# A change to a kernel

A Trainium2 kernel in raw Bass. Each change is traced through the code before it is run; then its result is given, and at the end why.

## The inputs

From the reference program:

~~~python
D_MODEL = 1024
BATCH = 1
SEQ = 512
DEPTH = 2
GRID_W = 64
CTX_LEN = 256
N_MIXERS = 2
HEAD_DIM = 64
N_Q_HEADS = D_MODEL // HEAD_DIM
N_KV_HEADS = N_Q_HEADS // 4
GQA_GROUP = N_Q_HEADS // N_KV_HEADS
Q_DIM = N_Q_HEADS * HEAD_DIM
KV_DIM = N_KV_HEADS * HEAD_DIM
WINDOW = 128
ATTN_BLOCK = 128
ROPE_THETA = 10000.0
ROPE_AXIS_DIM = HEAD_DIM // 2
CONV_WIDTH = 3
D_FF_DENSE = 2816
N_EXPERTS = 8
TOP_K = 2
D_FF_EXPERT = 3584
MOE_BLOCK = 128
LN_EPS = 1e-5
MASK_VALUE = -1e30
DEEPNORM_ALPHA = (2 * DEPTH) ** 0.25
DEEPNORM_BETA = (8 * DEPTH) ** -0.25
N_ATTN_LAYERS = (DEPTH + N_MIXERS - 1) // N_MIXERS
N_CONV_LAYERS = DEPTH // N_MIXERS
N_DENSE_LAYERS = (DEPTH + 1) // 2
N_MOE_LAYERS = DEPTH // 2
kernel_name = 'hybrid_window_gqa_shortconv_moe_dit'
_drawn_inputs = setup_inputs
def setup_inputs(seed: int = 0) -> dict:
    key = jax.random.key(seed)
    ks = jax.random.split(key, 22)
    D = D_MODEL
    def nrm(k, shape, scale):
        return jax.random.normal(k, shape, jnp.float32) * scale
    return {
        'x': nrm(ks[0], (BATCH, SEQ, D), 1.0),
        'c': nrm(ks[1], (BATCH, D), 1.0),
        'ctx': nrm(ks[2], (BATCH, CTX_LEN, D), 1.0),
        'c_ctx': nrm(ks[3], (D,), 1.0),
        'w_mod': nrm(ks[4], (DEPTH, D, 6 * D), 0.5 * D ** -0.5),
        'b_mod': nrm(ks[5], (DEPTH, 6 * D), 0.01),
        'ln_g': 1.0 + nrm(ks[6], (DEPTH, 2, D), 0.02),
        'ln_b': nrm(ks[7], (DEPTH, 2, D), 0.02),
        'attn_w_qkv': nrm(ks[8], (N_ATTN_LAYERS, D, Q_DIM + 2 * KV_DIM), D ** -0.5),
        'attn_w_o': nrm(ks[9], (N_ATTN_LAYERS, Q_DIM, D), Q_DIM ** -0.5 * DEEPNORM_BETA),
        'attn_sink': nrm(ks[10], (N_ATTN_LAYERS, N_Q_HEADS), 0.5),
        'conv_w_in': nrm(ks[11], (N_CONV_LAYERS, D, 3 * D), D ** -0.5),
        'conv_w': nrm(ks[12], (N_CONV_LAYERS, CONV_WIDTH, D), CONV_WIDTH ** -0.5),
        'conv_w_out': nrm(ks[13], (N_CONV_LAYERS, D, D), D ** -0.5 * DEEPNORM_BETA),
        'ffn_w1': nrm(ks[14], (N_DENSE_LAYERS, D, D_FF_DENSE), D ** -0.5),
        'ffn_w3': nrm(ks[15], (N_DENSE_LAYERS, D, D_FF_DENSE), D ** -0.5),
        'ffn_w2': nrm(ks[16], (N_DENSE_LAYERS, D_FF_DENSE, D), D_FF_DENSE ** -0.5 * DEEPNORM_BETA),
        'moe_router': nrm(ks[17], (N_MOE_LAYERS, D, N_EXPERTS), D ** -0.5),
        'moe_w1': nrm(ks[18], (N_MOE_LAYERS, N_EXPERTS, D, D_FF_EXPERT), D ** -0.5),
        'moe_w3': nrm(ks[19], (N_MOE_LAYERS, N_EXPERTS, D, D_FF_EXPERT), D ** -0.5),
        'moe_w2': nrm(ks[20], (N_MOE_LAYERS, N_EXPERTS, D_FF_EXPERT, D), D_FF_EXPERT ** -0.5 * DEEPNORM_BETA),
    }
def setup_inputs(seed=0):
    import zlib
    import numpy as np
    out = dict(_drawn_inputs(seed))
    spreads = {}
    factors = {'ctx': 6.689, 'c_ctx': 3.238, 'b_mod': 6.411, 'attn_sink': 64.0}
    for name, (base, spread) in spreads.items():
        noise = np.random.default_rng([zlib.crc32(name.encode()), seed]).standard_normal(out[name].shape)
        drawn = base * np.exp(spread * noise) if base else spread * noise
        out[name] = __import__('jax').numpy.asarray(drawn.astype(out[name].dtype))
    for name, factor in factors.items():
        out[name] = (out[name] * factor).astype(out[name].dtype)
    return out
~~~

## The kernel

This version passes the check below. Parts that the changes do not touch are left out, as marked.

~~~python
from contextlib import ExitStack, contextmanager
import concourse.bass as bass
from concourse import mybir
F32 = mybir.dt.float32
F32R = mybir.dt.float32r
I32 = mybir.dt.int32
U32 = mybir.dt.uint32
ALU = mybir.AluOpType
ACT = mybir.ActivationFunctionType
AX = mybir.AxisListType
P = 128
D = 1024
# ... lines 13 to 15 left out
HD = 64
# ... lines 17 to 19 left out
NE = 8
# ... lines 21 to 67 left out
RC = {"ones": (0, 128), "upper": (128, 256), "iota": (256, 264), "base": (264, 272)}
N_RC = 272
class Turns:
# ... lines 71 to 75 left out
        for i, per in self.levels:
# ... lines 77 to 85 left out
    def counted(self, i, per):
        before = dict(self.at)
# ... lines 88 to 95 left out
    def loop(self, eng, count, per, start=0):
        before = dict(self.at)
# ... lines 98 to 107 left out
def program(nc, small, xT_in, ctxT_in, rope, maskin, rconst, lnrow, w_mod, w_pre, w_moe, out):
    with ExitStack() as ctx:
# ... lines 110 to 192 left out
        HT = put("ht", [P, 4, D], F32, o_al)
        XTH = put("xth", [P, KD, CAP], F32R, o_xz)
        XTL = put("xtl", [P, KD, CAP], F32R, o_xz + 8192)
        XR = put("xr", [P, 4, D], F32, r2)
# ... lines 197 to 208 left out
        RT = put("rt", [P, N_RC], F32, r2 + 45088)
# ... lines 210 to 227 left out
        MM = put("mm", [P, 4, NE], F32, o + 1760)
# ... lines 229 to 262 left out
        PS = ctx.enter_context(nc.psum_tensor("ps", [P, 8, 512], F32))
        xg_d = nc.dram_tensor("dispatched_x", [N_ROWS, D], F32).ap()
# ... lines 265 to 294 left out
        mask_ready, pos_full, gate_in, gate_exp = map(sem, ("choice_ready", "pos_full", "gate_in", "gate_exp"))
        wra_ready, wsum_ready, spread_full, ht_ready, xr_ready = map(sem, (
            "router_scaled", "router_sums", "affine_rows_full", "ht_ready", "xr_ready"))
        tr_full, tr_free = sem("rows_full"), sem("rows_free")
        dest_ready, routed, back_ready = sem("dest_ready"), sem("routed"), sem("gather_rows_ready")
        piece_read = [sem(f"piece_read_{n}") for n in ("up_first", "up_second", "down_first", "down_second")]
        zero_ready, zeroed, scattered = sem("zero_ready"), sem("zeroed"), sem("scattered")
# ... lines 302 to 322 left out
        ones = RT[:, 0:P]
        upper = RT[:, P:2 * P]
# ... lines 325 to 488 left out
        def attention_pe(pe, second_done):
            pe.wait_ge(rope_done, 8)
            pe.wait_ge(kv_ready, 3)
            def scores(s):
# ... lines 493 to 496 left out
                def part(f, c, n, keys):
                    rows_ = slice(HD * f, HD * f + HD)
                    at = score_at(s, f, c)
                    return pe.matmul(PSF[:, at:at + BLK * n], Q[rows_, j, b * BLK:(b + 1) * BLK], keys[rows_],
                                     start=True, stop=True, skip_group_check=True)
# ... lines 502 to 515 left out
            def row_sums(t):
                pe.wait_ge(rs_ready, t + 1)
                for q in range(2):
                    for f in range(2):
                        h = batch_cols(t).start + 2 * q + f
                        ins = pe.matmul(PSF[HD * f:HD * f + HD, ROWS_AT + q * BLK:ROWS_AT + (q + 1) * BLK],
                                        RS[:, h:h + 1].to_broadcast([P, HD]), ident, start=True, stop=True,
                                        skip_group_check=True, tile_position=(0, HD * f))
# ... lines 524 to 531 left out
            def values(p, chunks):
                b, kp, n = p // 8, p % 8 // 4, n_keys(p)
                for c in chunks:
                    for f in range(2):
# ... lines 536 to 538 left out
                        ins = pe.matmul(PS[HD * f:HD * f + HD, 7, (p % 2) * BLK:(p % 2 + 1) * BLK], v,
                                        PTS[p % 2][:, n * f + c, :], start=(c == 0), stop=(c == n - 1),
                                        skip_group_check=True, tile_position=(0, HD * f))
# ... lines 542 to 660 left out
        def _(pool):
# ... lines 662 to 700 left out
            for i in range(4):
                pool.wait_ge(ht_ready, i + 1)
                for c in range(2):
                    pool.indirect_dma_start(xg_d[:, :], bass.IndirectOffsetOnAxis(ap=DI[:, c, i:i + 1], axis=0),
                                            HT[:, i, :], None).then_inc(scattered, 16)
# ... lines 706 to 741 left out
        def _(act):
# ... lines 743 to 941 left out
            for i in range(4):
                act.wait_ge(tr_full, i + 1)
                act.activation(XR[:, i, :].rearrange("p (b n) -> p b n", b=2), PS[:, 2 + 2 * (i % 2):4 + 2 * (i % 2), :],
                               ACT.Identity, bias=SHIFTS[:, i:i + 1], scale=RSTD[:, i:i + 1]).then_inc(tr_free, 1)
# ... lines 946 to 1033 left out
        def _(dve):
# ... lines 1035 to 1357 left out
                    if name == "dn2":
                        coefs(2, 1, 1, 0, 1)
                    if name == "co":
                        coefs(3, 2, 1, 3, 4)
                        router_weights()
                    gate = modcol(layer, 2 if name in ("o", "co") else 5)
                    lastpart = name in NORMS
                    tiles = DOWN6 if name == "dn1" else [[2 * j, 2 * j + 1] for j in range(4)]
                    dve.wait_ge(mod_free, mf[0])
                    if name in ("dn0", "co"):
                        dve.wait_ge(xz_ready, 2 * KD if name == "dn0" else 4 * KD)
                    for j, h in enumerate(svs):
                        if j + 1 < ns or not lastpart:
                            nx = svs[(j + 1) % ns]
                            split(nx, nx)
                        if name in ("o", "dn2") and j + 2 == ns:
                            split(1, 1)
                        if lastpart and j + 1 == ns:
                            if name == "co":
                                low_part(0)
                                low_part(1)
                            else:
                                last_unit(NORMS[name], gate)
                                mf[0] += 1
                                continue
                            dve.wait_ge(half_done, 1)
                        else:
                            done(h)
                        for k in tiles[j]:
                            bank = k % 4
                            if lastpart and k == KD - 1:
                                done(h)
                            ins = residual(k, PS[:, bank, :], gate)
                            if lastpart:
                                nz[0] += 1
                                ins.then_inc(z_ready, 1)
                                dve.wait_ge(z_ready, nz[0])
                                if k % 2:
                                    dve.sem_inc(pair_free[bank // 2], 1)
                                if k < KD - 2:
                                    sums(k, NORMS[name])
                                else:
                                    ns_[0] += 1
                            else:
                                step(ins)
                                if k % 2:
                                    dve.sem_inc(pair_free[bank // 2], 1)
                        if name == "co" and j == 0:
                            mod_batch(N_MODB - 1)
                    if name == "co":
                        last_norm()
            def by_token(a):
                return a.rearrange("p (b o) -> p b o", o=1).to_broadcast([P, NBLK, NE])
            def by_expert(a):
                return a.rearrange("p (o e) -> p o e", o=1).to_broadcast([P, NBLK, NE])
            dve.wait_ge(shift_ready, 5)
            dve.tensor_tensor(LG[:], zl[:, :, 0:NE], by_token(RSTD[:]), ALU.mult)
            step(dve.tensor_tensor(PB[:], by_expert(CSB[:, 0:NE]), by_token(SHIFTS[:]), ALU.mult))
            step(dve.tensor_tensor(PB[:], PB[:], by_expert(CSB[:, NE:2 * NE]), ALU.add))
            step(dve.tensor_tensor(LG[:], LG[:], PB[:], ALU.add))
            for i in range(4):
                ins = dve.max(MX[:, i, :], LG[:, i, :])
            step(ins)
            for i in range(4):
                ins = dve.max_index(IX[:, i, :], MX[:, i, :], LG[:, i, :])
            step(ins)
            step(dve.tensor_copy(IXF[:], IX[:, :, 0:2]))
            dve.wait_ge(rc_in, 16)
            for c in range(2):
                ins = dve.tensor_tensor(OH[:, c], by_expert(RT[:, 256:264]), IXF[:, :, c:c + 1].to_broadcast([P, NBLK, NE]),
                                        ALU.is_equal)
            step(ins)
            dve.tensor_copy(RI[:, 0:1], RT[:, 256 + NO_KIND:257 + NO_KIND])
            dve.tensor_tensor(MM[:], OH[:, 0], OH[:, 1], ALU.add).then_inc(mask_ready, 1)
            dve.tensor_tensor(DD[:, 0, :], MX[:, :, 1], MX[:, :, 0], ALU.subtract).then_inc(gate_in, 1)
            def affine_tile(dst, i, first, second):
                src = XR[:, i, :].rearrange("p (b n) -> p b n", b=2)
                d = dst[:, i, :].rearrange("p (b n) -> p b n", b=2)
                step(dve.tensor_tensor(d, src, PS[:, first:first + 2, :], ALU.mult))
                return dve.tensor_tensor(d, d, PS[:, second:second + 2, :], ALU.add)
# ... lines 1438 to 1445 stand in the diff
            step(dve.tensor_tensor_scan(OV[:, 1, :], RT[:, 0:8], OV[:, 0, :], 0.0, ALU.mult, ALU.add))
            step(dve.tensor_scalar(ADJ[:], OV[:, 1, :], float(CAP), float((NE - 2) * CAP), ALU.mult, ALU.add))
            dve.tensor_scalar(PT1[:].rearrange("p t e -> p (t e)"), PS[:, 2, 0:32], float(CAP), None, ALU.is_ge)
            dve.tensor_scalar(INP[:].rearrange("p t e -> p (t e)"), PS[:, 2, 0:32], float(P), None, ALU.is_ge)
            step(dve.tensor_tensor(ADJ[:], ADJ[:], RT[:, 264:272], ALU.subtract))
            dve.tensor_tensor(PB[:], PS[:, 2, 0:4 * NE].rearrange("p (b e) -> p b e", b=NBLK), by_expert(RT[:, 264:272]),
                              ALU.add)
            step(dve.tensor_tensor(PT1[:], PT1[:], by_expert(ADJ[:]), ALU.mult))
            step(dve.tensor_tensor(PB[:], PB[:], PT1[:], ALU.add))
            for c in range(2):
                ins = dve.tensor_tensor(OP[:, c], OH[:, c], PB[:], ALU.mult)
# ... lines 1457 to 1462 stand in the diff
            for x in range(MAX_OVER):
                step(dve.tensor_scalar(OV[:, 2, :], OV[:, 1, :], float(x), None, ALU.is_le))
                step(dve.tensor_reduce(RF[:, 8 + x:9 + x], OV[:, 2, :], AX.X, ALU.add))
            counts = RF[:, 0:8]
            iota = RT[:, 256:264]
            dve.tensor_scalar(PIECED[:], counts, float(P), None, ALU.is_gt)
            dve.tensor_scalar(BEFORE[:], counts, float(P + PIECE), None, ALU.is_gt)
            step(dve.tensor_scalar(PIECE_ADD[:], iota, float(PIECE_AREA - CAP), float(PIECE_ROWS - P), ALU.mult, ALU.add))
            step(dve.scalar_tensor_tensor(out=PIECE_ADD[:], in0=BEFORE[:], scalar=float(PIECE), in1=PIECE_ADD[:],
                                          op0=ALU.mult, op1=ALU.add))
            step(dve.tensor_tensor(BEFORE[:], BEFORE[:], PIECED[:], ALU.add))
            step(dve.scalar_tensor_tensor(out=PIECED[:], in0=counts, scalar=float(P + PIECE_MAX), in1=PIECED[:],
                                          op0=ALU.is_le, op1=ALU.mult))
            step(dve.scalar_tensor_tensor(out=counts, in0=counts, scalar=float(P + PIECE_MAX), in1=BEFORE[:],
                                          op0=ALU.is_gt, op1=ALU.add))
            dve.tensor_copy(RI[:, 1:13], RF[:, 0:12])
            step(dve.tensor_tensor_scan(BEFORE[:], RT[:, 0:8], PIECED[:], 0.0, ALU.mult, ALU.add))
            dve.tensor_tensor(TTF[:], PIECED[:].rearrange("p (e o) -> p e o", o=1).to_broadcast([P, NE, GROUPS]),
                              iota[:, 0:GROUPS].rearrange("p (o g) -> p o g", o=1).to_broadcast([P, NE, GROUPS]), ALU.mult)
            step(dve.tensor_tensor(BEFORE[:], BEFORE[:], PIECED[:], ALU.subtract))
            step(dve.tensor_scalar(BEFORE[:], BEFORE[:], float(GROUPS), 1.0, ALU.mult, ALU.add))
            step(dve.tensor_tensor(TT[:].rearrange("p (e g) -> p e g", e=NE), TTF[:],
                                   BEFORE[:].rearrange("p (e o) -> p e o", o=1).to_broadcast([P, NE, GROUPS]), ALU.add))
            step(dve.memset(BEFORE[:], 0.0))
            dve.sem_inc(routed, 1)
            step(dve.tensor_tensor(PIECE_ADD[:], PIECE_ADD[:], PIECED[:], ALU.mult))
            step(dve.tensor_tensor(INP[:], INP[:], by_expert(PIECE_ADD[:]), ALU.mult))
            step(dve.tensor_tensor(PB[:], PB[:], INP[:], ALU.add))
            for c in range(2):
                ins = dve.tensor_tensor(OP[:, c], OH[:, c], PB[:], ALU.mult)
            step(ins)
            step(dve.tensor_reduce(DF[:], OP[:], AX.X, ALU.add))
            step(dve.tensor_copy(BACK[:], DF[:]))
            dve.wait_ge(gate_exp, 1)
            step(dve.tensor_scalar(DD[:, 2, :], DD[:, 1, :], 1.0, None, ALU.add))
            step(dve.reciprocal(GA[:, 0, :], DD[:, 2, :]))
            dve.tensor_tensor(GA[:, 1, :], DD[:, 1, :], GA[:, 0, :], ALU.mult).then_inc(back_ready, 1)
            def gated(q):
                dve.wait_ge(se_ready, t.n("se"))
                dve.tensor_tensor(HE[:], SE[:], up_view(q, 1), ALU.mult).then_inc(he_ready, 1)
            def hidden(q):
                dve.wait_ge(hh_ready, t.n("hh"))
                dve.tensor_tensor(HL[:].rearrange("p a n -> p (a n)"), PS[:, 2 * q, :],
                                  HH[:].rearrange("p a n -> p (a n)").bitcast(F32), ALU.subtract).then_inc(hl_ready, 1)
            def token_tiles(i):
                q = XT_ORDER[i]
                dve.wait_ge(xth_ready, t.n("xth"))
                dve.tensor_tensor(XTL[:, 2 * q:2 * q + 2, :].rearrange("p k n -> p (k n)"), PS[:, q, :],
                                  XTH[:, 2 * q:2 * q + 2, :].rearrange("p k n -> p (k n)").bitcast(F32),
                                  ALU.subtract).then_inc(xtl_ready, 1)
            def result(r):
                dve.wait_ge(y_full, r)
                dve.wait_ge(ys_free, r)
                dve.tensor_copy(YS[:, 1, :].rearrange("p (b n) -> p b n", b=2), PS[:, 6:8, :]).then_inc(ys_b, 1)
            def group(upto=None):
                gated(0)
                low_part(4)
                hidden(0)
                low_part(0)
                low_part(1)
                gated(1)
                low_part(5)
                hidden(1)
                if upto is not None:
                    for i in range(3):
                        token_tiles(i)
                low_part(2)
                if upto is not None:
                    token_tiles(3)
                    result(upto)
                low_part(3)
            def last_group(r):
                gated(0)
                low_part(4)
                hidden(0)
                gated(1)
                low_part(5)
                hidden(1)
                result(r)
            turn = {("hs", h): 1 for _, h in WHERE.values()}
# ... lines 1543 to 1571 left out
            dve.wait_ge(spread_full, 4)
            for i in range(4):
                ins = affine_tile(XR, i, 0, 2)
# ... lines 1575 to 1581 left out
            def mixed(i):
# ... lines 1583 to 1586 left out
                dve.tensor_tensor(ZF[i][:], ZF[i][:], XR[:, i, :], ALU.add).then_inc(zf_ready, 1)
# ... lines 1588 to 1613 left out
        def _(pe):
            t = Turns()
            def three(outp, wh, wl, ah, al, first, last):
                pe.matmul(outp, wh, ah, start=first, stop=False, skip_group_check=True)
                pe.matmul(outp, wh, al, start=False, stop=False, skip_group_check=True)
                return pe.matmul(outp, wl, ah, start=False, stop=last, skip_group_check=True)
# ... lines 1620 to 1657 left out
            def mod_unit(r, outs):
                pe.wait_ge(raw_loaded[r], t.n(("raw", r)) * 16)
                for k in range(KD):
                    j = 32 * (k % 4)
                    ins = pe.matmul(outs[j:j + 32, :], SILP[:, k, :], raw8(r)[:, k, :], start=(k < 4), stop=(k >= 4),
                                    skip_group_check=True, tile_position=(0, j))
# ... lines 1664 to 1666 left out
            for p in range(MOD_A // 2 + 1):
# ... lines 1668 to 1672 left out
                if p >= 1:
                    pe.wait_ge(mrow_ready, p)
                    for c in range(4):
                        at = 2 * (4 * (p - 1) + c)
                        ins = pe.matmul(PS[:, 7, at:at + 2], MP[p - 1][:, c * P:(c + 1) * P], SEL[:], start=True,
                                        stop=True, skip_group_check=True)
# ... lines 1679 to 1685 left out
            def mod_cols(e):
# ... lines 1687 to 1689 left out
                for c in range(4):
                    at = 4 * e + c
                    ins = pe.matmul(PS[:, 7, at:at + 1], MP[e][:, c * P:(c + 1) * P], SEL[:, 0:1], start=True, stop=True,
                                    skip_group_check=True)
                if e == MOD_E // 2 - 1:
                    ins.then_inc(mod_full, 1)
            def half_stats(stage, h):
# ... lines 1697 to 1700 left out
                for col, src in ((0, ZS), (1, QS)):
                    for b in range(2):
                        at = 4 * h + 2 * col + b
                        ins = pe.matmul(PS[:, 7, at:at + 1], src[:, (2 * h + b) * BLK:(2 * h + b + 1) * BLK], mean_w[:, 0:1],
                                        start=True, stop=True, skip_group_check=True)
                ins.then_inc(stats_full, 1)
            def half_rows(stage, h):
                pe.wait_ge(shift_ready, 2 * (stage - 1) + h + 1)
                for part, src in enumerate((RSTD, SHIFTS)):
                    for b in range(2):
                        at = HALF * part + b * BLK
                        ins = pe.matmul(PS[:, 6 - h, at:at + BLK], src[:, 2 * h + b:2 * h + b + 1].to_broadcast([P, P]), ident,
                                        start=True, stop=True, skip_group_check=True)
# ... lines 1714 to 1730 left out
            def row_logits(k):
# ... lines 1732 to 1734 left out
                for b in range(NBLK):
                    pe.matmul(PS[:, 7, (NE + 1) * b:(NE + 1) * (b + 1)], XZ[:, k, b * BLK:(b + 1) * BLK], WRA[:, k, :],
                              start=(k == 0 and b == 0), stop=(k == KD - 1), skip_group_check=True)
            def last_stats():
                def squares(src, last):
                    for b in range(NBLK):
                        at = (NE + 1) * NBLK + b
                        ins = pe.matmul(PS[:, 7, at:at + 1], src[:, b * BLK:(b + 1) * BLK], mean_w[:, 0:1],
                                        start=False, stop=last, skip_group_check=True)
# ... lines 1744 to 1752 left out
            def mod_batch(n):
                pe.wait_ge(mod_sums, (n + 1) * MOD_B)
                pe.wait_ge(mod_free, t.n("mod"))
                if n == N_MODB - 1:
                    pe.wait_ge(rc_in, 16)
                    pe.wait_ge(wsum_ready, 1)
                    pe.matmul(PS[:, 7, 2 * NE:4 * NE], ones, WSUM[:], start=True, stop=True, skip_group_check=True)
                for c in range(2 * MOD_B):
                    at = (n % 2) * MOD_B + c // 2
                    ins = pe.matmul(PS[:, 7, c:c + 1], MSB[:, at, (c % 2) * P:(c % 2 + 1) * P], mean_w[:, 0:1],
                                    start=True, stop=True, skip_group_check=True)
# ... lines 1764 to 1830 left out
                        for r, h, j in pos[2:]:
                            up_unit(r, h, j)
                    else:
                        rper.update({("pair", 0): ns // 2, ("pair", 1): ns // 2})
                        with t.loop(pe, count, rper) as i:
                            for r, h, j in pos:
                                up_unit(r, h, j)
                    fl_n += count * ns
                elif name == "dn1":
                    pe.wait_ge(fl_ready, fl_n - 1)
                    nk = FF_PARTS[1]
                    for r, h, j in pos:
                        ready(r, h)
                        hi = HI[h][:].rearrange("p (a n) -> p a n", n=P)
                        lo = LO[h][:].rearrange("p (a n) -> p a n", n=P)
                        for a in range(16):
                            d, k = divmod(16 * j + a, nk)
                            if k == 0 and d % 2 == 0:
                                pair((d // 2) % 2)
                            if (d, k) == (0, nk - 1):
                                pe.wait_ge(fl_ready, fl_n)
                            ins = three(PS[:, d % 4, :], hi[:, a, :], lo[:, a, :], FH[:, k, :], FL[:, k, :],
                                        k == 0, k == nk - 1)
                        ins.then_inc(unit_done[h], 1)
                elif name == "conv":
                    rper.update({("pair", 0): 1, ("pair", 1): 1, ("pair", 2): 1})
                    for r, h, j in pos[:2]:
                        ready(r, h)
                        pair(j)
                    units_by_half(svs[:2], wide, 2)
                    ready(2, 2)
                    pair(2)
                    unit_k(2, [PS[:, 4, :], PS[:, 5, :]])
                    with t.loop(pe, count - 1, rper, 1) as i:
                        for r, h, j in pos:
                            ready(r, h)
                            pair(j)
                            unit_k(h, [PS[:, 2 * j, :], PS[:, 2 * j + 1, :]])
                    fl_n += count
                else:
                    a_, l_ = (AH, AL) if name == "o" else (FH, FL)
                    if name == "o":
                        pe.wait_ge(ol_ready, 4 * NBLK)
                    else:
                        pe.wait_ge(fl_ready, fl_n - 1)
                    newest = KD - 2 if name == "co" else KD - 1
                    for r, h, j in pos:
                        ready(r, h)
                        pair(j % 2)
                        if name in ("o", "dn2") and j + 1 == ns:
                            unit_by_half(h, NORMS[name], a_, l_)
                            continue
                        unit_k(h, [PS[:, 2 * (j % 2), :], PS[:, 2 * (j % 2) + 1, :]], a_, l_,
                               last=(newest, fl_n) if j == 0 and name != "o" else None,
                               half=name == "co" and j + 1 == ns,
                               between=(4, 5) if name == "co" and j + 1 == ns else ())
                        if name == "co" and j in (1, 2):
                            row_logits(2 * j - 2)
                            row_logits(2 * j - 1)
                        if name == "co" and j == 0:
                            mod_batch(N_MODB - 1)
                if name == "co":
                    last_stats()
            def rows(i):
                if i < 2:
                    pair(1 + i)
                else:
                    pe.wait_ge(tr_free, i - 1)
                if i == 2:
                    pe.wait_ge(dest_ready, 1)
                for k in range(KD):
                    ins = pe.transpose(PS[:, 2 + 2 * (i % 2) + k // 4, (k % 4) * P:(k % 4 + 1) * P],
                                       XZ[:, k, i * P:(i + 1) * P], ident)
                ins.then_inc(tr_full, 1)
            def spread(bank, which):
                for k in range(KD):
                    ins = pe.matmul(PS[:, bank + k // 4, (k % 4) * P:(k % 4 + 1) * P],
                                    COEF[:, 3, which, k:k + 1].to_broadcast([P, P]), ident, start=True, stop=True,
                                    skip_group_check=True)
                ins.then_inc(spread_full, 1)
# ... lines 1911 to 1928 stand in the diff
                r, _ = WHERE[j]
                pe.wait_ge(raw_used[r], t.n(("raw", r)) + 1)
            def token_tiles(i):
                q = XT_ORDER[i]
                for k in (2 * q, 2 * q + 1):
                    for s in range(2):
                        ins = pe.transpose(PS[:, q, (k % 2) * CAP + s * P:(k % 2) * CAP + (s + 1) * P],
                                           XG[:, s, k * P:(k + 1) * P], ident)
                ins.then_inc(xt_full, 1)
            def piece_up(q, m):
                outs = PS[:, 2 * q + 1, :].rearrange("p (a n) -> p a n", a=2)
                wide = 2 * m
                for k in range(KD):
                    for j in range(P // m):
                        ins = pe.matmul(outs[m * j:m * (j + 1), :, 0:wide], XTF[:, k, 0:m],
                                        RAWU[q][:, :, k, wide * j:wide * (j + 1)], start=(k == 0), stop=(k == KD - 1),
                                        skip_group_check=True, tile_position=(0, m * j))
                ins.then_inc(piece_read[q], 1)
            def up_part(q, tiles, s, i, k, first, last):
                hi, lo = ((HIA, LOA), (HIB, LOB))[q]
                cols_ = slice(s * P, (s + 1) * P)
                return three(PS[:, 2 * q + s, :], XTH[:, k, cols_], XTL[:, k, cols_], hi[:, :, k, :], lo[:, :, k, :],
                             first, last)
            def with_piece(kind, part):
                if kind is not None:
                    with pe.If(kind > 0):
                        with pe.If(kind < 2):
                            part(PIECE)
                        with pe.If(kind > 1):
                            part(PIECE_MAX)
            def up_first(tiles, r, kind):
                for j in (0, 1):
                    arrived(j)
                ks = [k for i in XT_ORDER for k in (2 * i, 2 * i + 1)]
                for s in range(tiles):
                    for i, k in enumerate(ks):
                        if s == 0 and i % 2 == 0:
                            pe.wait_ge(xtl_ready, r * 4 - (3 - i // 2))
                        if i == KD - 1:
                            with_piece(kind, lambda m: piece_up(0, m))
                        ins = up_part(0, tiles, s, i, k, i == 0, i == KD - 1)
                ins.then_inc(up_done[0], 1)
            def up_second(tiles, g, kind):
                for j in (2, 3):
                    arrived(j)
                with_piece(kind, lambda m: piece_up(1, m))
                for s in range(tiles):
                    for k in range(KD):
                        ins = up_part(1, tiles, s, k, k, k == 0, k == KD - 1)
                        if (s, k) == (0, 2):
                            with pe.If(g < 1):
                                t.skip("he", -1)
                                turn_hidden(0, tiles, kind)
                ins.then_inc(up_done[1], 1)
            def turn_piece(q, m):
                turned_ = PS[:, 2 * q, :].rearrange("p (k n) -> p k n", k=2)
                if m == PIECE:
                    for h in range(2):
                        pe.matmul(turned_[64 * h:64 * h + 64, :, P:P + m], HE[:, 1, 0:64],
                                  ident.rearrange("p (k h n) -> p k h n", k=2, h=2)[:, :, h, :], start=True, stop=True,
                                  skip_group_check=True, tile_position=(0, 64 * h))
                else:
                    pe.transpose(turned_[:, :, P:P + m], HE[:, 1, 0:P], ident)
            def turn_hidden(q, tiles, kind):
                pe.wait_ge(he_ready, t.n("he"))
                with_piece(kind, lambda m: turn_piece(q, m))
                for k in range(2):
                    for s in range(tiles):
                        ins = pe.transpose(PS[:, 2 * q, k * CAP + s * P:k * CAP + (s + 1) * P],
                                           HE[:, s, k * P:(k + 1) * P], ident)
                ins.then_inc(ht_full, 1)
            def piece_down(q, m):
                w = RAW[WHERE[4 + q][0]][:].rearrange("p (k n) -> p k n", k=2)
                wide = 8 * m
                for k in range(2):
                    for c in range(P // m):
                        ins = pe.matmul(PS[m * c:m * (c + 1), 6, 0:wide], HF[:, k, 0:m], w[:, k, wide * c:wide * (c + 1)],
                                        start=False, stop=True, skip_group_check=True, tile_position=(0, m * c))
                ins.then_inc(piece_read[2 + q], 1)
            def down(q, tiles, kind):
# ... lines 2009 to 2022 left out
            def expert(tiles, r, more, kind=None):
# ... lines 2024 to 2026 left out
                with t.loop(pe, GROUPS, turn) as g:
# ... lines 2028 to 2032 left out
                    with pe.If(g < 1):
                        pe.wait_ge(ys_a, r)
                        pe.wait_ge(ys_b, r)
                        for b in range(4):
                            pe.matmul(PS[:, 4 + b, 0:1], ident, BEFORE[:, 0:1], start=True, stop=True, skip_group_check=True)
# ... lines 2038 to 2051 left out
            def by_count(e):
                kind = pe.value_load(RI[0:1, bass.ds(e, 1)], min_val=0, max_val=NO_KIND)
                with pe.If(kind == 3):
                    n = pe.snap(finished, min_val=0, max_val=NE - 1)
                    with t.counted(n, turn_e):
                        expert(2, n + 1, e < NE)
                    pe.reg_add(finished, finished, 1)
                with pe.If(kind < 3):
                    n = pe.snap(finished, min_val=0, max_val=NE - 1)
                    with t.counted(n, turn_e):
                        expert(1, n + 1, e < NE, kind)
                    pe.reg_add(finished, finished, 1)
            with pe.Fori(0, NE + 1) as e:
                by_count(e)
                with pe.If(e < 1):
                    pe.wait_ge(tr_free, 4)
# ... lines 2068 to 2084 left out
            for k in range(KD):
                ins = pe.matmul(PS[:, 4 + k // 4, (k % 4) * P:(k % 4 + 1) * P], mean_w, DG[:, k, :], start=True, stop=True,
                                skip_group_check=True)
            ins.then_inc(g2_full, 1)
            for i in range(4):
# ... lines 2090 to 2094 left out
                for b in range(2):
                    for c in range(2):
                        ins = pe.matmul(PS[:, (2 * i + 6) % 8 + b, :], DGA[:, 2 * i + c, :],
                                        YG[i][c][:, 512 * b:512 * b + 512], start=(c == 0), stop=(c == 1),
                                        skip_group_check=True)
# ... lines 2100 to 2108 left out
    order = [8 * kp + 4 * h + g for kp in range(2) for g in range(4) for h in range(2)]
# ... lines 2110 to 2187 left out
~~~

## The check

Each version is built for the chip and then run in the instruction-level simulator with its race detector on. The run must end, and the outputs must be finite and agree with the reference within bounds. A version can fail by a data race, a semaphore race, a deadlock, NaN or inf, wrong values, a read of memory that it has not written, or a refusal by the build. The simulator fills memory that was never written with NaN and refuses most reads of bytes that still belong to an earlier tile.

## Change 1, to the kernel above

~~~diff
--- before.py
+++ after.py
@@ -1438,8 +1438,10 @@
             def row_tile(i):
                 dve.wait_ge(tr_free, i + 1)
                 affine_tile(HT, i, 0, 6).then_inc(ht_ready, 1)
-            dve.wait_ge(spread_full, 2)
-            row_tile(0)
+            first_row = HT[:, 0, :].rearrange("p (b n) -> p b n", b=2)
+            dve.wait_ge(tr_free, 1)
+            dve.wait_ge(spread_full, 1)
+            dve.tensor_tensor(first_row, XR[:, 0, :].rearrange("p (b n) -> p b n", b=2), PS[:, 0:2, :], ALU.mult)
             dve.wait_ge(pos_full, 1)
             step(dve.tensor_copy(RF[:, 0:8], PS[:, 2, 32:40]))
             step(dve.tensor_scalar(OV[:, 0, :], RF[:, 0:8], float(CAP), None, ALU.is_gt))
@@ -1457,6 +1459,8 @@
             step(ins)
             step(dve.tensor_reduce(DF[:], OP[:], AX.X, ALU.add))
             dve.tensor_copy(DI[:], DF[:]).then_inc(dest_ready, 1)
+            dve.wait_ge(spread_full, 2)
+            dve.tensor_tensor(first_row, first_row, PS[:, 6:8, :], ALU.add).then_inc(ht_ready, 1)
             for i in range(1, 4):
                 row_tile(i)
             step(dve.tensor_copy(RF[:, 11:12], OV[:, 1, 7:8]))
@@ -1911,18 +1915,18 @@
             rows(0)
             pair(0)
             spread(0, 0)
+            pe.wait_ge(tr_free, 1)
+            pe.wait_ge(mask_ready, 1)
+            counted = PS[:, 2, 0:40].rearrange("p (t e) -> p t e", e=NE)
+            pe.matmul(counted[:, 1:5, :], ones, MM[:], start=True, stop=False, skip_group_check=True)
+            pe.matmul(counted[:, 0:1, :], upper, MM[:, 0:1, :], start=False, stop=False, skip_group_check=True)
+            pe.matmul(counted[:, 1:4, :], upper, MM[:, 1:4, :], start=False, stop=False, skip_group_check=True)
+            for j in range(3, 0, -1):
+                ins = pe.matmul(counted[:, 5 - j:5, :], ones, MM[:, 0:j, :], start=False, stop=(j == 1),
+                                skip_group_check=True)
+            ins.then_inc(pos_full, 1)
             pe.wait_ge(shift_ready, 5)
             spread(6, 1)
-            pe.wait_ge(tr_free, 1)
-            pe.wait_ge(mask_ready, 1)
-            for i in range(4):
-                for j in range(i + 1):
-                    pe.matmul(PS[:, 2, 8 * i:8 * i + 8], ones if j < i else upper, MM[:, j, :], start=(j == 0),
-                              stop=(j == i), skip_group_check=True)
-            for j in range(4):
-                ins = pe.matmul(PS[:, 2, 32:40], ones, MM[:, j, :], start=(j == 0), stop=(j == 3),
-                                skip_group_check=True)
-            ins.then_inc(pos_full, 1)
             for i in range(1, 4):
                 rows(i)
             def arrived(j):
~~~

### Trace

1. The diff, in order.
   - DVE hunk a: `wait_ge(spread_full, 2)` and `row_tile(0)` go. In come `first_row` (a view of HT row 0), waits `tr_free` 1 and `spread_full` 1, and a bare multiply of XR row 0 by banks 0-1 into HT row 0.
   - DVE hunk b: after `dest_ready`, wait `spread_full` 2, then add banks 6-7 in place and increment `ht_ready`.
   - PE hunk: the counting block on bank 2, columns 0..39, moves ahead of `wait_ge(shift_ready, 5)` and `spread(6, 1)`. It is rewritten from 14 matmuls to 6, sharing one `start=True`.

2. Do the six matmuls give the same sums? Call M0..M3 the four `MM[:, j, :]`, O the product with `ones`, U with `upper`.
   - Old: block i (columns 8i..8i+7) = O of all Mj with j<i, plus U(Mi), for i = 0..3. Block 4 = O(M0+M1+M2+M3).
   - New first matmul, `counted[:, 1:5, :]` with all of MM: block 1 = O M0, block 2 = O M1, block 3 = O M2, block 4 = O M3.
   - Second: block 0 = U M0. Third, `counted[:, 1:4, :]` with `MM[:, 1:4, :]`: blocks 1, 2, 3 gain U M1, U M2, U M3.
   - Loop j=3: blocks 2, 3, 4 gain O M0, O M1, O M2. j=2: blocks 3, 4 gain O M0, O M1. j=1: block 4 gains O M0.
   - Totals: block 1 = O M0 + U M1; block 2 = O(M0+M1) + U M2; block 3 = O(M0+M1+M2) + U M3; block 4 = all four. Each equals the old one. The operands are zeros and ones with small integer sums, so the new order of addition changes nothing.

3. Is block 0 accumulated onto stale transpose output? `rows(0)` wrote columns 0..511 of bank 2. The first count matmul has `start=True`, with all 128 output partitions. The Trainium skill's PSUM page says such a matmul clears the written bits of the whole 2 KiB bank in the quadrants it writes, not only of its own columns. So columns 0..7 are clear when `upper` times M0 arrives with `start=False`, and it overwrites. Columns 8..39 have their bits set and accumulate afterwards. No second `start=True` falls in this bank before the group ends. The `stop` flag on j=1 has no accumulation effect.

4. Shapes and legality of the new operands: `PS[:, 2, 0:40]` splits into 5 by 8. Pairs are [P,4,8] with [P,4,8], [P,1,8] with [P,1,8], [P,3,8] with [P,3,8], then [P,j,8] with [P,j,8], as `5-j:5` has j blocks. Output lies inside one bank. All are F32 as before. The DVE multiply has one PSUM input and one SBUF input; the add likewise. The local name `counted` does not hide `t.counted`, which is an attribute.

5. Does the count block collide with readers of bank 2? ACT reads banks 2-3 for i=0 and increments `tr_free`; PE still waits `tr_free` 1 before the first count. `MM` is written by the DVE instruction that increments `mask_ready`, and PE waits for it. `ones` and `upper` come under `rc_in`, waited on PE in the last `mod_batch`. `pos_full` is attached to the last matmul, and matmuls complete in program order, so DVE reads finished values. The next writer of bank 2 is `rows(2)`, behind `dest_ready` 1. DVE reads of bank 2 (RF copy, PT1, INP, PB) all precede the DI copy that raises it, with steps between. No unordered pair remains.

6. Is the bare multiply safe? It reads banks 0-1. `spread(0, 0)` fills bank 0 for k=0..3 and bank 1 for k=4..7, and its last matmul raises `spread_full` to 1. XR row 0 is complete at `tr_free` 1. The shortened wait therefore covers exactly what is read. The following DVE work neither reads HT nor XR row 0.

7. The multiply carries no increment; can the add read stale HT bytes? The VectorE page warns that a same-engine read-after-write needs a semaphore or intervening op. Between them stand `step(dve.tensor_copy(RF[:, 0:8], ...))`, many further `step` calls and the DI copy. The body of `step` is not printed. The surrounding code uses it on the last of several DVE instructions (such as the four `dve.max` before `step(ins)`) to cover the earlier ones, and the multiply precedes the RF copy in the strict FIFO. It is covered. The in-place add reads and writes the same addresses elementwise.

8. Does anything overwrite the half-made row 0 meanwhile? Formerly row 0 was finished before that same run of DVE work and had to survive until the scatter, so those buffers could not lie over it. The offsets of `o_al` are otherwise not printed. Earlier readers of HT's bytes on PE lie before `spread(0, 0)` in its order, so value 1 of `spread_full` already follows them. The dropped wait for value 2 also carried PE's `shift_ready` 5, but DVE itself waited for that before the logits.

9. Banks 6-7: `spread(6, 1)` keeps `shift_ready` 5 and now also follows `mask_ready`, so it starts after the logits read `zl`. That tightens the order. It raises `spread_full` to 2, and DVE waits for 2 before the add. Row tiles 1..3 use banks 0-1 and 6-7 after that wait, with both spreads complete.

10. Is there a cycle? PE: `rows(0)`, `spread(0,0)`, `tr_free` 1, `mask_ready` 1, counts, `spread(6,1)`, `rows(1)`. DVE raises `mask_ready` before any of its waits on `tr_free` or `spread_full`. It then needs `tr_free` 1, `spread_full` 1 and `pos_full`, all available without the second spread. It raises `dest_ready` before waiting for `spread_full` 2, and PE reaches that spread without `dest_ready`. `rows(2)` needs `tr_free` 1 and `dest_ready`; `rows(3)` needs `tr_free` 2; row tile 3 needs `tr_free` 4. All are reachable. ACT's printed loop needs only `tr_full`; its omitted lines are not guessed at.

11. Semaphores: `spread_full` still has PE as sole incrementer at 1 and 2, and the later wait for 4 is unchanged. `ht_ready` still gets one increment for row 0, then 1..3 in order, so Pool's `i + 1` waits match. Pool scatters row 0 only after the add.

12. Forecast: nothing found breaks. The riskiest new access is block 0's `start=False` write into bank 2 after old transpose data, closed by the first matmul's `start=True` on `counted[:, 1:5, :]`. Next is the un-incremented multiply, closed by the `step` calls before the add. The version should pass.

Verdict before the run: it passes the check (chance of passing: 93 in 100).

### Result

The version passed the check. It also gave the right result on a Trainium2 chip.

## Why change 1 passed

A near version failed with a data race:

~~~text
RaceCondition: Single-core race (core 0)
WRITE(dispatched_x) without proper synchronization with prior op WRITE(dispatched_x) that updates scattered to 16, but this WRITE only waited on scattered >= 0. Both are SDMA packets (numbered per (queue, engine) ring, over the whole run, in the order their producers registered them): prior is packet #57 on SWDGE queue 0 (qPoolDynamic) engine 6; current is packet #59 on SWDGE queue 0 (qPoolDynamic) engine 0: different SDMA engines of one queue, and nothing but a waited semaphore orders packets across engines. Remedy: wait the earlier DMA's semaphore before issuing the later one, or keep every  [cut]
[cut]
~~~

From that version to this one:

~~~diff
--- before.py
+++ after.py
@@ -1920,5 +1920,5 @@
             counted = PS[:, 2, 0:40].rearrange("p (t e) -> p t e", e=NE)
             pe.matmul(counted[:, 1:5, :], ones, MM[:], start=True, stop=False, skip_group_check=True)
-            pe.matmul(counted[:, 0:1, :], upper, MM[:, 0:1, :], start=True, stop=True, skip_group_check=True)
+            pe.matmul(counted[:, 0:1, :], upper, MM[:, 0:1, :], start=False, stop=False, skip_group_check=True)
             pe.matmul(counted[:, 1:4, :], upper, MM[:, 1:4, :], start=False, stop=False, skip_group_check=True)
             for j in range(3, 0, -1):
~~~

The place most easily broken is the shared count group in bank 2. The skill's PSUM page gives the deciding rule: `start=True` clears the written bits of the whole 2 KiB bank in the quadrants written, whatever columns the matmul names. Here only `counted[:, 1:5, :]` carries it. Columns 0..7 are then clear, so `upper` times M0 overwrites the old transpose data, while columns 8..39 keep their bits and accumulate.

The near version had `start=True` on `counted[:, 0:1, :]` too. That cleared the bits the first matmul had just set. The next matmul overwrote blocks 1, 2 and 3, losing O M0, O M1 and O M2; block 4 was overwritten at j=3, losing O M3. The offsets within each expert came out too small, so tokens of different blocks likely received the same row index in `DI`. The scatters to `xg_d` are issued without waiting for one another, which is harmless only while their rows are distinct. Repeated rows fit the message: two writes of `dispatched_x`, the second having waited only for `scattered >= 0`. The message, as far as it is printed, names neither the rows nor the matmul, but these flags are the only difference.

The split row 0 holds because `spread_full` 1 covers banks 0-1, `spread_full` 2 covers banks 6-7, and stepped DVE work separates multiply from add.

The trace in hindsight. Step 3 decided it: one `start=True` clears the bank, and no second one falls inside the group. Step 2's recount also holds: six matmuls replace 14 and give the same five blocks. Step 7 rests on the unprinted body of `step`. Step 8 rests on the unprinted value of `o_al` and guesses where PE's earlier readers of those bytes lie. Step 9 names `zl`, whose definition is not printed. Step 10 leaves open the unprinted `pair`. The simulator pass settles these doubts for the check; the separate chip run shows only a right result there.

To carry over. When several column groups of one PSUM bank are merged into one accumulation on trn2, check that in each quadrant written only the first matmul issued there has `start=True`, and rerun the later ones with the whole bank's bits, in the quadrants written, cleared at each such flag. A wrong count that feeds scatter indices can surface as a race on the scattered rows.
